# A change to a kernel

A Trainium2 kernel in Tile. Each change is traced through the code before it is run; then its result is given, and at the end why.

## The inputs

From the reference program:

~~~python
D_MODEL = 1024
BATCH = 1
SEQ = 1024
DEPTH = 2
MEM_LEN = 256
Q_BLOCK = 128
MAX_GROUPS = 8
N_BRANCHES = 4
BRANCH_WIDTH = 256
MLA_HEADS = 4
MLA_NOPE = 64
MLA_ROPE = 32
MLA_V = 64
MLA_Q_RANK = 384
MLA_KV_RANK = 256
ROPE_THETA = 10000.0
SB_HEADS = 4
SB_HEAD_DIM = 64
FOX_HEADS = 4
FOX_HEAD_DIM = 64
MEM_HEADS = 4
MEM_HEAD_DIM = 64
MERGE_RANK = 128
RMS_EPS = 1e-6
LN_EPS = 1e-5
DEEPNORM_ALPHA = (2 * DEPTH) ** 0.25
DEEPNORM_BETA = (8 * DEPTH) ** -0.25
IN_SPLITS = (
    MLA_Q_RANK,
    MLA_KV_RANK,
    MLA_ROPE,
    3 * SB_HEADS * SB_HEAD_DIM,
    3 * FOX_HEADS * FOX_HEAD_DIM,
    FOX_HEADS,
    MEM_HEADS * MEM_HEAD_DIM,
    N_BRANCHES * BRANCH_WIDTH,
    MERGE_RANK,
)
IN_WIDTH = sum(IN_SPLITS)
kernel_name = "hybrid_mla_stickbreak_fox_memory_deepnorm"
_drawn_inputs = setup_inputs
def setup_inputs(seed: int = 0) -> dict:
    key = jax.random.key(seed)
    ks = jax.random.split(key, 16)
    f32 = jnp.float32
    def nrm(k, shape, scale):
        return jax.random.normal(k, shape, f32) * scale
    x = nrm(ks[0], (BATCH, SEQ, D_MODEL), 1.0)
    mem = nrm(ks[1], (BATCH, MEM_LEN, D_MODEL), 1.0)
    offsets = jax.random.randint(ks[2], (BATCH, 1), 0, 4096, dtype=jnp.int32)
    positions = (jnp.arange(SEQ, dtype=jnp.int32)[None, :] + offsets).astype(jnp.int32)
    w_in = nrm(ks[3], (DEPTH, D_MODEL, IN_WIDTH), D_MODEL ** -0.5)
    mla_q_norm = 1.0 + nrm(ks[4], (DEPTH, MLA_Q_RANK), 0.02)
    mla_w_qb = nrm(ks[5], (DEPTH, MLA_Q_RANK, MLA_HEADS * (MLA_NOPE + MLA_ROPE)), MLA_Q_RANK ** -0.5)
    mla_kv_norm = 1.0 + nrm(ks[6], (DEPTH, MLA_KV_RANK), 0.02)
    mla_w_kvb = nrm(ks[7], (DEPTH, MLA_KV_RANK, MLA_HEADS * (MLA_NOPE + MLA_V)), MLA_KV_RANK ** -0.5)
    fox_forget_bias = jax.random.uniform(ks[8], (DEPTH, FOX_HEADS), f32, 1.0, 4.0)
    w_mem_kv = nrm(ks[9], (DEPTH, D_MODEL, 2 * MEM_HEADS * MEM_HEAD_DIM), D_MODEL ** -0.5)
    w_merge_up = nrm(ks[10], (DEPTH, MERGE_RANK, N_BRANCHES * D_MODEL), MERGE_RANK ** -0.5)
    w_branch = nrm(ks[11], (DEPTH, N_BRANCHES, BRANCH_WIDTH, D_MODEL), BRANCH_WIDTH ** -0.5 * DEEPNORM_BETA)
    w_out = nrm(ks[12], (DEPTH, D_MODEL, D_MODEL), D_MODEL ** -0.5 * DEEPNORM_BETA)
    ln_gain = 1.0 + nrm(ks[13], (DEPTH, D_MODEL), 0.02)
    ln_bias = nrm(ks[14], (DEPTH, D_MODEL), 0.02)
    return {"x": x, "mem": mem, "positions": positions, "w_in": w_in,
            "mla_q_norm": mla_q_norm, "mla_w_qb": mla_w_qb,
            "mla_kv_norm": mla_kv_norm, "mla_w_kvb": mla_w_kvb,
            "fox_forget_bias": fox_forget_bias, "w_mem_kv": w_mem_kv,
            "w_merge_up": w_merge_up, "w_branch": w_branch, "w_out": w_out,
            "ln_gain": ln_gain, "ln_bias": ln_bias}
def setup_inputs(seed=0):
    import zlib
    import numpy as np
    out = dict(_drawn_inputs(seed))
    spreads = {}
    factors = {'mem': 7.113,
     'mla_q_norm': 8.0,
     'mla_w_qb': 6.643,
     'mla_kv_norm': 8.0,
     'mla_w_kvb': 5.13,
     'fox_forget_bias': 4.014,
     'w_mem_kv': 6.679}
    for name, (base, spread) in spreads.items():
        noise = np.random.default_rng([zlib.crc32(name.encode()), seed]).standard_normal(out[name].shape)
        drawn = base * np.exp(spread * noise) if base else spread * noise
        out[name] = __import__('jax').numpy.asarray(drawn.astype(out[name].dtype))
    for name, factor in factors.items():
        out[name] = (out[name] * factor).astype(out[name].dtype)
    return out
~~~

## The kernel

This version passes the check below. Parts that the changes do not touch are left out, as marked.

~~~python
from contextlib import ExitStack
import numpy as np
import concourse.bass as bass
import concourse.tile as tile
from concourse import mybir
from concourse._compat import with_exitstack
from concourse.masks import make_identity
F32 = mybir.dt.float32
F32R = mybir.dt.float32r
I32 = mybir.dt.int32
AF = mybir.ActivationFunctionType
ALU = mybir.AluOpType
AX = mybir.AxisListType
PSUM = bass.MemoryType.PSUM
DRAM = bass.MemoryType.DRAM
P = 128
D = 1024
S = 1024
DEPTH = 2
NB = S // P
KT = D // P
MEM = 256
QR, KVR, ROPE = 384, 256, 32
HALF = 512
BIG = float(2.0**100)
ALPHA = float((2 * DEPTH) ** 0.25)
# ... lines 27 to 34 left out
TWO_PI = 2.0 * np.pi
ALL = slice(0, P)
def two_pi_parts():
    parts, rest = [], TWO_PI
    for bits in (8, 9, 10):
        e = int(np.floor(np.log2(rest)))
        q = 2.0 ** (e - bits + 1)
        c = np.floor(rest / q) * q
        parts.append(float(c))
        rest -= c
    parts.append(float(np.float32(rest)))
    return parts
@with_exitstack
def decoder_trunk(ctx: ExitStack, tc: tile.TileContext, x, mem, positions, w_in, mla_q_norm, mla_w_qb,
                  mla_kv_norm, mla_w_kvb, fox_forget_bias, w_mem_kv, w_merge_up, w_branch, w_out,
                  ln_gain, ln_bias, out, dump=None):
    nc = tc.nc
    act, dve, pool, pe = nc.scalar, nc.vector, nc.gpsimd, nc.tensor
    cp = ctx.enter_context(tc.tile_pool(name="cp", bufs=1))
    up = ctx.enter_context(tc.tile_pool(name="up", bufs=64))
    wp = ctx.enter_context(tc.tile_pool(name="wp", bufs=7))
    rp = ctx.enter_context(tc.tile_pool(name="rp", bufs=3))
    hp = ctx.enter_context(tc.tile_pool(name="hp", bufs=4))
    tp = ctx.enter_context(tc.tile_pool(name="tp", bufs=2))
    sp = ctx.enter_context(tc.tile_pool(name="sp", bufs=8))
    psc = ctx.enter_context(tc.tile_pool(name="psc", bufs=2, space=PSUM))
    pst = ctx.enter_context(tc.tile_pool(name="pst", bufs=2, space=PSUM))
    psj = ctx.enter_context(tc.tile_pool(name="psj", bufs=2, space=PSUM))
    dp = ctx.enter_context(tc.tile_pool(name="dp", bufs=1, space=DRAM))
    uid = [0]
    def nm(s):
        uid[0] += 1
        return f"{s}_{uid[0]}"
    def U(s, dt=F32R):
        return up.tile([P, HALF], dt, tag="U", name=nm(s))
    def W(s):
        return wp.tile([P, S], F32, tag="W", name=nm(s))
    def TMP(s="tmp"):
        return tp.tile([P, HALF], F32, tag="tmp", name=nm(s))
    def SM(s, n=1):
        return sp.tile([P, 16], F32, tag="sm", name=nm(s))[:, :n]
    def PJ(s="pj"):
        return psj.tile([P, HALF], F32, tag="pj", name=nm(s))
    def PT(s="pt"):
        return pst.tile([P, HALF], F32, tag="pt", name=nm(s))
    def PS(s="sc"):
        return psc.tile([P, S], F32, tag="sc", name=nm(s))
    def f(ap):
        return ap.bitcast(F32)
    def split_evac(src, h, l, scale=None):
        if scale is None:
            act.copy(h, src)
            dve.tensor_tensor(l, src, f(h), ALU.subtract)
        else:
            act.activation(h, src, AF.Copy, scale=scale)
            dve.scalar_tensor_tensor(l, src, scale, f(h), ALU.mult, ALU.subtract)
    def split_pool(src, h, l):
        pool.tensor_scalar(h, src, 1.0, 1.0, ALU.mult, ALU.mult)
        pool.tensor_tensor(l, src, f(h), ALU.subtract)
    ident = cp.tile([P, P], F32, name="ident")
    make_identity(nc, ident)
    ident_r = cp.tile([P, P], F32R, name="ident_r")
    act.copy(ident_r, ident)
    mask = cp.tile([P, S], F32, name="mask")
    pool.memset(mask, 0.0)
    pool.affine_select(mask[:, S - P:], mask[:, S - P:], [[-1, P]], ALU.is_ge, -BIG, base=0, channel_multiplier=1)
    strict = cp.tile([P, P], F32, name="strict")
    pool.memset(strict, 0.0)
    pool.affine_select(strict, strict, [[-1, P]], ALU.is_gt, -BIG, base=0, channel_multiplier=1)
    strict_r = cp.tile([P, P], F32R, name="strict_r")
    act.copy(strict_r, strict)
    ones = cp.tile([P, P], F32, name="ones")
    pool.memset(ones, 1.0)
    tri = cp.tile([P, P], F32, name="tri")
    pool.affine_select(tri, ones, [[1, P]], ALU.is_ge, 0.0, base=0, channel_multiplier=-1)
    pos_i = cp.tile([P, NB], I32, name="pos_i")
    nc.sync.dma_start(pos_i, positions.rearrange("o (b p) -> p (o b)", p=P), allow_slow_non_contiguous=True)
    pos_f = cp.tile([P, NB], F32, name="pos_f")
    dve.tensor_copy(pos_f, pos_i)
    inv = cp.tile([P, 16], F32, name="inv")
    freqs = (10000.0 ** (-np.arange(0, ROPE, 2, dtype=np.float64) / ROPE)).astype(np.float32)
    for j in range(16):
        pool.memset(inv[:, j:j + 1], float(freqs[j]))
    cosT = cp.tile([P, NB, 16], F32, name="cosT")
    sinT = cp.tile([P, NB, 16], F32, name="sinT")
    ang = wp.tile([P, NB, 16], F32, tag="W", name="ang")
    turns = wp.tile([P, NB, 16], F32, tag="W", name="turns")
# ... lines 122 to 125 left out
    for dst, shift in ((sinT, 0.0), (cosT, 0.25)):
        dve.tensor_scalar(turns, ang, float(1.0 / TWO_PI), shift, ALU.mult, ALU.add)
        dve.tensor_scalar(turns, turns, magic, 1.0, ALU.add, ALU.mult)
        dve.tensor_scalar(turns, turns, -magic, 1.0, ALU.add, ALU.mult)
        prev = ang
        for c in parts:
            dve.scalar_tensor_tensor(dst, turns, -c, prev, ALU.mult, ALU.add)
            prev = dst
        if shift:
            dve.tensor_scalar(dst, dst, float(TWO_PI * shift), 1.0, ALU.add, ALU.mult)
        dve.tensor_scalar(dst, dst, 3.1415925, -3.1415925, ALU.min, ALU.max)
        act.activation(dst, dst, AF.Sin)
    xs = dp.tile([S, D], F32, name="xs")
    ckv_d = dp.tile([S, KVR], F32, name="ckv_d")
    cq_d = dp.tile([QR, S], F32, name="cq_d")
    y_d = dp.tile([2 * KVR, S], F32, name="y_d")
    def rsqrt(dst, m, n):
        t = SM("rs_t", n)
        act.activation(t, m, AF.Ln)
        act.activation(dst, t, AF.Exp, scale=-0.5)
        dve.tensor_tensor(t, dst, dst, ALU.mult)
        dve.tensor_tensor(t, t, m, ALU.mult)
        dve.tensor_scalar(t, t, -0.5, 1.5, ALU.mult, ALU.add)
        dve.tensor_tensor(dst, dst, t, ALU.mult)
    xT = {}
    def transpose_x(half, tiles):
        for k in range(KT):
            ps = PT("xtp")
            for t in range(4):
                pe.transpose(ps[:, t * P:(t + 1) * P], tiles[t](k), ident)
            h, l = U("xTh"), U("xTl")
            split_evac(ps, h, l)
            xT[(k, half)] = (h, l)
    def wload(src, nk, c0, cols, queue=None):
        v = src.rearrange("(k p) c -> p k c", p=P)
        res = []
        per = HALF // cols
        for k0 in range(0, nk, per):
            n = min(per, nk - k0)
            raw = rp.tile([P, HALF], F32, tag="wr", name=nm("wr"))[:, :n * cols].rearrange("p (k c) -> p k c", c=cols)
            nc.sync.dma_start(raw, v[:, k0:k0 + n, c0:c0 + cols])
            wh = hp.tile([P, HALF], F32R, tag="wh", name=nm("wh"))[:, :n * cols].rearrange("p (k c) -> p k c", c=cols)
            wl = hp.tile([P, HALF], F32R, tag="wl", name=nm("wl"))[:, :n * cols].rearrange("p (k c) -> p k c", c=cols)
            split_pool(raw, wh, wl)
            for k in range(n):
                res.append((wh[:, k, :], wl[:, k, :]))
        return res
    def wload_u(src, nk, c0, cols, tag):
        res = []
        for k in range(nk):
            raw = rp.tile([P, HALF], F32, tag="wr", name=nm("wr"))[:, :cols]
            nc.sync.dma_start(raw, src[k * P:(k + 1) * P, c0:c0 + cols])
            wh, wl = U(tag + "h")[:, :cols], U(tag + "l")[:, :cols]
            split_pool(raw, wh, wl)
            res.append((wh, wl))
        return res
    def passes(ps, stat, mov, nk):
        for k in range(nk):
            (ah, al), (bh, bl) = stat[k], mov[k]
            pe.matmul(ps, ah, bh, start=k == 0, stop=False)
            pe.matmul(ps, ah, bl, start=False, stop=False)
            pe.matmul(ps, al, bh, start=False, stop=k == nk - 1)
            yield
    pending = []
    class Stream:
        def __init__(self):
            self.todo = []
            self.ready = []
        def add(self, src, nk, c0, cols=P):
            self.todo.append((src, nk, c0, cols))
        def pull(self):
            if self.todo:
                self.ready.append(wload(*self.todo.pop(0)))
        def get(self):
            if not self.ready:
                self.pull()
            r = self.ready.pop(0)
            self.pull()
            return r
    st = Stream()
    def xmov(half):
        return [xT[(k, half)] for k in range(KT)]
    def proj(evac):
        w = st.get()
        for half in range(2):
            ps = PJ()
            yield from passes(ps, w, xmov(half), KT)
            evac(ps, half)
    def stack_pair(dst, scale, order="hl"):
        def evac(ps, half):
            a, b = U("opA"), U("opB")
            for t, r0 in ((a, 0), (b, 64)):
                lo = 64 - r0
                act.activation(t[r0:r0 + 64, :], ps[r0:r0 + 64, :], AF.Copy, scale=scale)
                dve.scalar_tensor_tensor(t[lo:lo + 64, :], ps[r0:r0 + 64, :], scale, f(t[r0:r0 + 64, :]),
                                         ALU.mult, ALU.subtract)
            dst[0].append(a)
            dst[1].append(b)
        return evac
    def v_from_T(vT, nblk):
# ... lines 226 to 237 left out
        return v
    def stream_qkv(base, pair):
        for i in range(3):
            st.add(w_in_l[0], KT, base + 256 * i + pair * P)
    def pair_qkv(op, scale):
        op["q"], op["k"] = ([], []), ([], [])
        yield from proj(stack_pair(op["q"], scale))
        yield from proj(stack_pair(op["k"], 1.0))
        vT = [None, None]
        def evac(ps, half):
            vT[half] = U("vT", F32)
            act.copy(vT[half], ps)
        yield from proj(evac)
        op["v"] = v_from_T(vT, NB)
        yield
    def swapped(q, head, qg):
        s2 = tp.tile([P, 256], F32R, tag="s2", name=nm("s2"), bufs=3)
        src = q[head][qg // 2][:, (qg % 2) * 256:(qg % 2) * 256 + 256]
        nc.sync.dma_start(f(s2[0:64, :]), f(src[64:128, :]))
        nc.sync.dma_start(f(s2[64:128, :]), f(src[0:64, :]))
        return s2
    class Unit:
        def __init__(self, op, head, qg, kind, aux=None):
            self.op, self.head, self.qg, self.kind, self.aux = op, head, qg, kind, aux
            self.p = []
        def prep(self):
            self.s2 = swapped(self.op["q"], self.head, self.qg)
        def qk(self, ps, off, i, keys, w):
            op, h, qg = self.op, self.head, self.qg
            c = (qg % 2) * 256 + i * P
            s1 = op["q"][h][qg // 2][:, c:c + P]
            s2 = self.s2[:, i * P:(i + 1) * P]
            sbm = self.kind == "sb"
            for c0 in range(0, w, HALF):
                n = min(HALF, w - c0)
                o = ps[:, off + c0:off + c0 + n]
                kk = keys(c0 // HALF)[:, :n]
                last = c0 + n == w
                pe.matmul(o, s1, kk, start=True, stop=False)
                fin = self.kind != "mla" and not (sbm and last)
                pe.matmul(o, s2, kk, start=False, stop=fin)
                if self.kind == "mla":
                    pe.matmul(o, op["qpe"][h][qg // 2][:, c:c + P], op["kpe"][c0 // HALF][:, :n], start=False, stop=True)
                if sbm and last:
                    pe.matmul(ps[:, off + w - P:off + w], ident_r, strict_r, start=False, stop=True)
        def scores(self):
            op, h = self.op, self.head
            if self.kind == "mem":
                ps = PS()
                for i in range(2):
                    self.qk(ps, i * MEM, i, lambda c: op["k"][h], MEM)
                    yield
                v3 = ps[:, :HALF].rearrange("p (i k) -> p i k", i=2)
                mx = SM("mx", 2)
                dve.tensor_reduce(mx, v3, AX.X, ALU.max, negate=True)
                p = W("p")
                sm = SM("sm", 2)
                for i in range(2):
                    act.activation(p[:, i * MEM:(i + 1) * MEM], ps[:, i * MEM:(i + 1) * MEM], AF.Exp,
                                   bias=mx[:, i:i + 1], accum_out=sm[:, i:i + 1])
                dve.reciprocal(sm, sm)
                for i in range(2):
                    pool.tensor_scalar(p[:, i * MEM:(i + 1) * MEM], p[:, i * MEM:(i + 1) * MEM], sm[:, i:i + 1], 1.0,
                                       ALU.mult, ALU.mult)
                    self.p.append(p[:, i * MEM:(i + 1) * MEM])
                return
            for i in range(2):
                qb = 2 * self.qg + i
                w = (qb + 1) * P
                ps = PS()
                self.qk(ps, 0, i, lambda c: op["k"][h][c], w)
                yield
                if self.kind == "sb":
                    rt, nt, lt = W("rt"), W("nt"), W("lt")
                    rt, nt, lt = rt[:, :w], nt[:, :w], lt[:, :w]
                    act.activation(nt, ps[:, :w], AF.Abs, scale=0.5)
                    dve.tensor_scalar(rt, ps[:, :w], 0.0, 1.0, ALU.max, ALU.mult)
                    act.activation(lt, nt, AF.Exp, scale=-2.0)
                    act.activation(lt, lt, AF.Ln, bias=1.0)
                    pool.tensor_tensor(nt, rt, nt, ALU.subtract)
                    dve.tensor_tensor_scan(lt[:, ::-1], rt[:, ::-1], lt[:, ::-1], 0.0, ALU.add, ALU.add)
                    dve.scalar_tensor_tensor(nt, nt, 2.0, lt, ALU.mult, ALU.subtract)
                    act.activation(nt, nt, AF.Exp)
                    self.p.append(nt)
                    continue
                p = W("p")[:, :w]
                if self.kind == "fox":
                    ckb, c_nat, hg = self.aux()
                    pool.tensor_scalar(p, ckb[:, :w], -1.0, c_nat[:, qb, hg:hg + 1], ALU.mult, ALU.add)
                    pool.affine_select(p[:, w - P:], p[:, w - P:], [[-1, P]], ALU.is_ge, -BIG, base=0, channel_multiplier=1)
                    bias = p
                else:
                    bias = mask[:, S - w:]
                mx, sm = SM("mx"), SM("sm")
                dve.tensor_tensor_reduce(out=p, in0=ps[:, :w], in1=bias, scale=-1.0, scalar=3.0e38, op0=ALU.add,
                                         op1=ALU.min, accum_out=mx)
                act.activation(p, p, AF.Exp, bias=mx, scale=-1.0, accum_out=sm)
                dve.reciprocal(sm, sm)
                pool.tensor_scalar(p, p, sm, 1.0, ALU.mult, ALU.mult)
                self.p.append(p)
        def chunks(self):
            if self.kind == "mem":
                return [[(0, 0, 0), (1, 1, 0)]]
            g = self.qg
            return [[(2 * j, 0, 0), (2 * j + 1, 1, 0)] for j in range(g)] + [[(2 * g, 1, 0), (2 * g + 1, 0, 1)]]
        def values(self):
            chs = self.chunks()
            y = PJ("y")[:, :256]
            held = []
            def av(j):
                ph, pl = held[j]
                seq = [(b, s, q0, ph) for b, s, q0 in chs[j]] + [(b, s, q0, pl) for b, s, q0 in reversed(chs[j])]
                for n, (b, s, q0, src) in enumerate(seq):
                    pe.matmul(y[:, q0 * P:256], self.op["v"][b][:, self.head, :], src[:, s * 256 + q0 * P:s * 256 + 256],
                              start=j == 0 and n == 0, stop=j == len(chs) - 1 and n == len(seq) - 1)
            for j, ch in enumerate(chs):
                pt = PT()
                lo = HALF
                for b, s, q0 in ch:
                    for i in range(q0, 2):
                        c = s * 256 + i * P
                        lo = min(lo, c)
                        pe.transpose(pt[:, c:c + P], self.p[i][:, b * P:(b + 1) * P], ident)
                ph = tp.tile([P, HALF], F32R, tag="ph", name=nm("ph"))
                pl = tp.tile([P, HALF], F32R, tag="pl", name=nm("pl"))
                split_evac(pt[:, lo:], ph[:, lo:], pl[:, lo:])
                held.append((ph, pl))
                yield
                if j:
                    av(j - 1)
                    yield
            av(len(chs) - 1)
            yt = self.op["y"][self.qg // 2]
            c = (self.qg % 2) * 256
            r0 = 64 * self.head
            t = TMP("yc")
            act.copy(t[r0:r0 + 64, :256], y[64 - r0:128 - r0, :])
            dve.tensor_tensor(yt[r0:r0 + 64, c:c + 256], y[r0:r0 + 64, :], t[r0:r0 + 64, :256], ALU.add)
            yield
    def chain(*gens):
        for g in gens:
            yield from g
    def drain(g):
        for _ in g:
            pass
    def steps(g, n):
        for _ in range(n):
            if next(g, 0) == 0:
                return
    def run(units, filler, total):
        order = []
        for u in units:
            order.append(u)
        gaps = sum(len(u.chunks()) * 2 + 2 for u in units)
        done = [0, 0]
        def gap():
            done[0] += 1
            want = done[0] * total // gaps
            steps(filler, want - done[1])
            done[1] = want
        for u in order[:2]:
            u.prep()
        prev = None
        for i, u in enumerate(order + [None]):
            if u is not None:
                if i + 2 < len(order):
                    order[i + 2].prep()
                for _ in u.scores():
                    gap()
            if prev is not None:
                for _ in prev.values():
                    gap()
            prev = u
        drain(filler)
    w_in_l = [None]
    def x_tiles(src, half):
        tiles = []
        for t in range(4):
            hs = []
            r = (half * 4 + t) * P
            xt = W("xn")
            nc.sync.dma_start(xt, src[r:r + P, :])
            tiles.append(lambda k, xt=xt: xt[:, k * P:(k + 1) * P])
        return tiles
    for half in range(2):
        transpose_x(half, x_tiles(x[0], half))
    for layer in range(DEPTH):
        w_in_l[0] = w_in[layer]
        last_layer = layer == DEPTH - 1
        xsrc = x[0] if layer == 0 else xs
        nc.scalar.preload_act_table_set("natural_log_exp_and_others")
        wA = []
        for k in range(KT):
            raw = rp.tile([P, HALF], F32, tag="wr", name=nm("wr"))[:, :292]
            nc.sync.dma_start(raw[:, :288], w_in[layer, k * P:(k + 1) * P, QR:QR + 288])
            nc.sync.dma_start(raw[:, 288:292], w_in[layer, k * P:(k + 1) * P, FF0:FF0 + 4])
            wh, wl = U("wAh")[:, :292], U("wAl")[:, :292]
            split_pool(raw, wh, wl)
            wA.append((wh, wl))
        stream_qkv(FOX0, 0)
        st.pull()
        ckv = [U("ckv", F32).rearrange("p (b c) -> p b c", b=2) for _ in range(4)]
        kpn = tp.tile([P, NB, ROPE], F32, tag="kpn", name=nm("kpn"), bufs=1)
        fn = tp.tile([P, NB, 4], F32, tag="fn", name=nm("fn"), bufs=1)
        ssk = SM("ssk", NB)
        for b in range(NB):
            ps = PJ("pA")
            toks = [tuple(t[:, (b % 4) * P:(b % 4) * P + P] for t in xT[(k, b // 4)]) for k in range(KT)]
            drain(passes(ps[:, :292], toks, wA, KT))
# ... lines 447 to 449 left out
            junk = TMP("junk")
            dve.tensor_tensor_reduce(out=junk[:, :256], in0=ckv[b // 2][:, b % 2, :], in1=ckv[b // 2][:, b % 2, :], scale=1.0,
                                     scalar=0.0, op0=ALU.mult, op1=ALU.add, accum_out=ssk[:, b:b + 1])
        del wA
        fb = tp.tile([P, 4], F32, tag="fb", name=nm("fb"), bufs=1)
        nc.sync.dma_start(fb, fox_forget_bias[layer].partition_broadcast(P))
        for h in range(4):
            dve.tensor_scalar(fn[:, :, h], fn[:, :, h], fb[:, h:h + 1], 1.0, ALU.add, ALU.mult)
        lf = tp.tile([P, NB, 4], F32, tag="lf", name=nm("lf"), bufs=1)
        act.activation(lf, fn, AF.Abs)
        act.activation(lf, lf, AF.Exp, scale=-1.0)
        act.activation(lf, lf, AF.Ln, bias=1.0)
        dve.tensor_scalar(fn, fn, 0.0, 1.0, ALU.min, ALU.mult)
        dve.tensor_tensor(lf, fn, lf, ALU.subtract)
        ps = PT("cum")
        lff = lf.rearrange("p b h -> p (b h)")
        pe.matmul(ps[:, 0:32], tri, lff, start=True, stop=True)
        pe.matmul(ps[:, 64:96], ones, lff, start=True, stop=True)
        c_nat = tp.tile([P, NB, 4], F32, tag="cn", name=nm("cn"), bufs=1)
        pre = tp.tile([P, NB, 4], F32, tag="pre", name=nm("pre"), bufs=1)
        tot = ps[:, 64:96].rearrange("p (b h) -> p b h", h=4)
        dve.memset(pre[:, 0, :], 0.0)
        for b in range(1, NB):
            dve.tensor_tensor(pre[:, b, :], tot[:, b - 1, :], pre[:, b - 1, :], ALU.add)
        dve.tensor_tensor(c_nat, ps[:, 0:32].rearrange("p (b h) -> p b h", h=4), pre, ALU.add)
        rk = SM("rk", NB)
        dve.tensor_scalar(ssk, ssk, 1.0 / KVR, 1e-6, ALU.mult, ALU.add)
        rsqrt(rk, ssk, NB)
        for b in range(NB):
            pool.tensor_scalar(ckv[b // 2][:, b % 2, :], ckv[b // 2][:, b % 2, :], rk[:, b:b + 1], 1.0, ALU.mult, ALU.mult)
            if b % 2:
                nc.sync.dma_start(ckv_d[(b - 1) * P:(b + 1) * P, :].rearrange("(b p) c -> p b c", p=P), ckv[b // 2])
        del ckv
        rot = tp.tile([P, NB, ROPE], F32, tag="rot", name=nm("rot"), bufs=1)
        rt2 = tp.tile([P, NB, 16], F32, tag="rt2", name=nm("rt2"), bufs=1)
        def rope(dst, src, cs, sn, t, mul):
            x1, x2 = src[..., 0:16], src[..., 16:32]
            mul(dst[..., 0:16], x1, cs, ALU.mult)
            mul(t, x2, sn, ALU.mult)
            mul(dst[..., 0:16], dst[..., 0:16], t, ALU.subtract)
            mul(dst[..., 16:32], x1, sn, ALU.mult)
            mul(t, x2, cs, ALU.mult)
            mul(dst[..., 16:32], dst[..., 16:32], t, ALU.add)
        rope(rot, kpn, cosT, sinT, rt2, pool.tensor_tensor)
        def ckb_for(hg):
            ps = PS("ckp")
            for b in range(NB):
                pe.transpose(ps[:, b * P:(b + 1) * P], c_nat[:, b, hg:hg + 1].broadcast_to((P, P)), ident)
            t = W("ckb")
            act.copy(t, ps)
            return t
        def fox_units(op, pair):
            us = []
            for h in range(2):
                cell = []
                def aux(h=h, cell=cell):
                    if not cell:
                        cell.append(ckb_for(2 * pair + h))
                    return cell[0], c_nat, 2 * pair + h
                us += [Unit(op, h, g, "fox", aux) for g in range(4)]
            return us
        def new_op():
            return {"y": [U("y", F32), U("y", F32)]}
        def units(op, kind):
            return [Unit(op, h, g, kind) for h in range(2) for g in range(4)]
        ys = {}
        fox = [{}, {}]
        sb = [{}, {}]
        mr = [None, None]
        def evac_mr(ps, half):
            mr[half] = U("mr", F32)
            act.copy(mr[half], ps)
        gq = tp.tile([P, 3], F32, tag="gq", name=nm("gq"), bufs=1)
        gk = tp.tile([P, 2], F32, tag="gk", name=nm("gk"), bufs=1)
        nc.sync.dma_start(gq, mla_q_norm[layer].rearrange("(k p) -> p k", p=P), allow_slow_non_contiguous=True)
        nc.sync.dma_start(gk, mla_kv_norm[layer].rearrange("(k p) -> p k", p=P), allow_slow_non_contiguous=True)
        def cq_all():
            cq = [[None, None] for _ in range(3)]
            sq = [None, None]
            for i in range(3):
                def evac(ps, half):
                    t = U("cq", F32)
                    act.copy(t, ps)
                    cq[i][half] = t
                    if i == 0:
                        sq[half] = U("sq", F32)
                        pool.tensor_tensor(sq[half], t, t, ALU.mult)
                    else:
                        q2 = TMP("q2")
                        pool.tensor_tensor(q2, t, t, ALU.mult)
                        pool.tensor_tensor(sq[half], sq[half], q2, ALU.add)
                yield from proj(evac)
            ss = SM("ssq", NB)
            ps = PT("ssp")
            for b in range(NB):
                pe.matmul(ps[:, 2 * b:2 * b + 1], sq[b // 4][:, (b % 4) * P:(b % 4) * P + P], ones[:, 0:1], start=True, stop=True)
            dve.tensor_scalar(ss, ps[:, 0:16].rearrange("p (b t) -> p b t", t=2)[:, :, 0], 1.0 / QR, 1e-6, ALU.mult, ALU.add)
            yield
            rq = SM("rq", NB)
            rsqrt(rq, ss, NB)
            yield
            for half in range(2):
                ps = PT("rqb")
                for b in range(4):
                    c = 4 * half + b
                    pe.transpose(ps[:, b * P:(b + 1) * P], rq[:, c:c + 1].broadcast_to((P, P)), ident)
                for i in range(3):
                    t = cq[i][half]
                    dve.scalar_tensor_tensor(t, t, gq[:, i:i + 1], ps, ALU.mult, ALU.mult)
                    nc.sync.dma_start(cq_d[i * P:(i + 1) * P, half * HALF:(half + 1) * HALF], t)
                yield
        mo = [{}, {}]
        def mem_prep():
            m2 = []
            for b in range(2):
                t = W("memn")
                nc.sync.dma_start(t, mem[0, b * P:(b + 1) * P, :])
                m2.append(t)
            memT = []
            for k0 in range(0, KT, 2):
                ps = PT("mtp")
                for k in range(2):
                    for b in range(2):
                        pe.transpose(ps[:, k * 256 + b * P:k * 256 + (b + 1) * P], m2[b][:, (k0 + k) * P:(k0 + k + 1) * P], ident)
                h, l = U("memh"), U("meml")
                split_evac(ps, h, l)
                for k in range(2):
                    memT.append((h[:, k * 256:(k + 1) * 256], l[:, k * 256:(k + 1) * 256]))
                yield
            for pair in range(2):
                w = st.get()
                ps = PJ("mk")
                yield from passes(ps[:, :MEM], w, memT, KT)
                a = U("mk")
                ks = (a[:, 0:MEM], a[:, MEM:])
                for t, r0 in zip(ks, (0, 64)):
                    lo = 64 - r0
                    act.copy(t[r0:r0 + 64, :], ps[r0:r0 + 64, :MEM])
                    dve.tensor_tensor(t[lo:lo + 64, :], ps[r0:r0 + 64, :MEM], f(t[r0:r0 + 64, :]), ALU.subtract)
                mo[pair]["k"] = ks
                w = st.get()
                ps = PJ("mv")
                yield from passes(ps[:, :MEM], w, memT, KT)
                t = TMP("mvT")
                act.copy(t[:, :MEM], ps[:, :MEM])
                mo[pair]["v"] = v_from_T([t], 2)
                yield
        gt = {}
        def gate(n, pair):
            def evac(ps, half):
                t = U("gate", F32)
                act.activation(t, ps, AF.Tanh, scale=0.5)
                dve.scalar_tensor_tensor(t, t, 1.0, ps, ALU.add, ALU.mult)
                if (n, pair) in ys:
                    y = ys[(n, pair)][half]
                    pool.tensor_tensor(y, y, t, ALU.mult)
                    if n != 2:
                        r = (0 if n == 1 else KVR) + pair * P
                        nc.sync.dma_start(y_d[r:r + P, half * HALF:(half + 1) * HALF], y)
                        ys[(n, pair)][half] = None
                else:
                    gt[(n, pair, half)] = t
            yield from proj(evac)
        drain(pair_qkv(fox[0], SC64))
        stream_qkv(FOX0, 1)
        stream_qkv(SB0, 0)
        fox[0].update(new_op())
        ys[(2, 0)] = fox[0]["y"]
        run(fox_units(fox[0], 0), pair_qkv(fox[1], SC64), 49)
        fox[0].clear()
        fox[1].update(new_op())
        ys[(2, 1)] = fox[1]["y"]
        stream_qkv(SB0, 1)
        run(fox_units(fox[1], 1), pair_qkv(sb[0], SC64), 49)
        fox[1].clear()
        sb[0].update(new_op())
        ys[(1, 0)] = sb[0]["y"]
# ... lines 627 to 630 left out
        run(units(sb[0], "sb"), pair_qkv(sb[1], SC64), 49)
        sb[0].clear()
        sb[1].update(new_op())
        ys[(1, 1)] = sb[1]["y"]
        for i in range(3):
            st.add(w_in_l[0], KT, i * P)
        for pair in range(2):
            st.add(w_mem_kv[layer], KT, pair * P)
            st.add(w_mem_kv[layer], KT, 256 + pair * P)
        run(units(sb[1], "sb"), chain(proj(stack_pair(mo[0]["q"], SC64)), proj(stack_pair(mo[1]["q"], SC64)), proj(evac_mr)), 48)
        sb[1].clear()
        for n, pair in ((2, 0), (2, 1), (1, 0), (1, 1), (3, 0), (3, 1), (0, 0), (0, 1)):
            st.add(w_in_l[0], KT, GZ0 + n * 256 + pair * P)
        drain(chain(cq_all(), mem_prep()))
        nc.scalar.preload_act_table_set("exp_and_others")
        for pair in range(2):
            mo[pair].update(new_op())
        run(units(mo[0], "mem") + units(mo[1], "mem"), chain(gate(2, 0), gate(2, 1), gate(1, 0), gate(1, 1)), 64)
        for pair in range(2):
            ys[(3, pair)] = mo[pair]["y"]
            mo[pair].clear()
        drain(chain(gate(3, 0), gate(3, 1), gate(0, 0), gate(0, 1)))
        xT.clear()
        wkv_h, wkv_l = [], []
        for k in range(2):
            raw = rp.tile([P, HALF], F32, tag="wr", name=nm("wr"))
# ... lines 657 to 660 left out
            split_pool(sv, hv, lv)
            wkv_h.append(h)
            wkv_l.append(l)
        ckvT = {}
        for half in range(2):
# ... lines 666 to 680 left out
        def wsl(h, l, n, c0):
            return [(h[k][:, c0:c0 + P], l[k][:, c0:c0 + P]) for k in range(n)]
        def mla_k(pair):
            for half in range(2):
                ps = PJ()
                yield from passes(ps, wsl(wkv_h, wkv_l, 2, pair * P), [ckvT[(k, half)] for k in range(2)], 2)
                stack_pair(ml[pair]["k"], 1.0)(ps, half)
        def mla_v(pair):
            vT = []
            for half in range(2):
                ps = PJ()
                yield from passes(ps, wsl(wkv_h, wkv_l, 2, 256 + pair * P), [ckvT[(k, half)] for k in range(2)], 2)
                t = U("vT", F32)
                act.copy(t, ps)
                vT.append(t)
            ml[pair]["v"] = v_from_T(vT, NB)
            yield
        t4 = wp.tile([P, NB, 4, ROPE], F32R, tag="W", name=nm("t4"))
# ... lines 699 to 710 left out
        def mla_q(half):
# ... lines 712 to 733 left out
            for b2 in range(2):
                t4 = wp.tile([P, 2, 4, 4, ROPE], F32R, tag="W", name=nm("qt4"))
                for b in range(2):
# ... lines 737 to 739 left out
                    dve.tensor_tensor(t[:, :, 1::2, :], qb_, f(t[:, :, 0::2, :]), ALU.subtract)
                    t4s.append(t)
            yield
            for h in range(4):
# ... lines 744 to 747 left out
                act.copy(o, pt)
                qpe[h].append(o)
            yield
        drain(chain(mla_k(0), mla_v(0), mla_k(1), mla_v(1)))
        del ckvT, wkv_h, wkv_l, t4
        wq_h, wq_l = [], []
        for k in range(3):
            raw = rp.tile([P, HALF], F32, tag="wr", name=nm("wr"))
# ... lines 756 to 758 left out
            for c0, c1, d0 in ((0, 64, 0), (64, 96, 256)):
                n = 4 * (c1 - c0)
                hv, lv = (t[:, d0:d0 + n].rearrange("p (h c) -> p h c", h=4) for t in (h, l))
                split_pool(sv[:, :, c0:c1], hv, lv)
            wq_h.append(h)
            wq_l.append(l)
        drain(chain(mla_q(0), mla_q(1)))
        del wq_h, wq_l
# ... lines 767 to 771 left out
        def split_y(n):
            for pair in range(2):
                for half in range(2):
                    y = ys[(n, pair)][half]
                    if y is None:
                        y = U("y", F32)
                        r = (0 if n == 1 else KVR) + pair * P
                        nc.sync.dma_start(y, y_d[r:r + P, half * HALF:(half + 1) * HALF])
                    h, l = U("ybh"), U("ybl")
                    split_evac(y, h, l, 0.25)
                    yb[(n, pair, half)] = (h, l)
                del ys[(n, pair)]
        acc = {}
        merged = {}
        def stream_merge(n):
            for ct in range(KT):
                st.add(w_merge_up[layer], 1, n * D + ct * P)
                st.add(w_branch[layer, n], 2, ct * P)
        def merge(n, first, final):
            if first:
                for half in range(2):
                    h, l = U("mrh"), U("mrl")
                    split_evac(mr[half], h, l)
                    mr[half] = (h, l)
            split_y(n)
            for ct in range(KT):
                wu = st.get()
                wb = st.get()
                for half in range(2):
                    pg = PJ("pg")
                    drain(passes(pg, wu, [mr[half]], 1))
                    t = TMP("mg")
                    act.activation(t, pg, AF.Tanh, scale=0.5)
                    yield
                    pb = PJ("pb")
                    drain(passes(pb, wb, [yb[(n, pr, half)] for pr in range(2)], 2))
                    if first:
                        acc[(ct, half)] = U("acc", F32)
                        dve.scalar_tensor_tensor(acc[(ct, half)], t, 1.0, pb, ALU.add, ALU.mult)
                    else:
                        a = acc[(ct, half)]
                        dve.scalar_tensor_tensor(t, t, 1.0, pb, ALU.add, ALU.mult)
                        pool.tensor_tensor(a, a, t, ALU.add)
                        if final:
                            h, l = U("mgh"), U("mgl")
                            split_evac(a, h, l)
                            merged[(ct, half)] = (h, l)
                            del acc[(ct, half)]
                    yield
            for pr in range(2):
                for half in range(2):
                    del yb[(n, pr, half)]
# ... lines 824 to 827 left out
        mg = chain(merge(2, True, False), merge(1, False, False), merge(3, False, False))
        run(units(ml[0], "mla") + units(ml[1], "mla"), mg, 96)
        stream_merge(0)
        for pair in range(2):
            for half in range(2):
                y = ml[pair]["y"][half]
                pool.tensor_tensor(y, y, gt[(0, pair, half)], ALU.mult)
            ys[(0, pair)] = ml[pair]["y"]
            ml[pair].clear()
        gt.clear()
        drain(merge(0, False, True))
        del mr
        nc.scalar.preload_act_table_set("natural_log_exp_and_others")
        gb = []
        for src in (ln_gain, ln_bias):
            t = W("lnp")
            nc.sync.dma_start(t, src[layer].partition_broadcast(P))
            gb.append(t)
        stats = tp.tile([P, NB, 2, 6], F32, tag="bst", name=nm("bst"), bufs=1)
        res = {}
        nat = {}
        def ln(t):
# ... lines 850 to 856 left out
            for half in range(2):
                c = slice(half * HALF, half * HALF + HALF)
                dve.tensor_scalar(o[:, c], res[(t, half)], mv[:, 0:1], r, ALU.subtract, ALU.mult)
                del res[(t, half)]
            pool.tensor_tensor(o, o, gb[0], ALU.mult)
            dve.tensor_tensor(o, o, gb[1], ALU.add)
            dst = out[0] if last_layer else xs
            nc.sync.dma_start(dst[t * P:(t + 1) * P, :], o)
            nat[t] = o
        for col in range(2):
            wo = wload_u(w_out[layer], KT, col * HALF, HALF, "wo")
            for t in range(NB):
                xr = U("xr", F32)
                nc.sync.dma_start(xr, xsrc[t * P:(t + 1) * P, col * HALF:(col + 1) * HALF])
                ps = PJ("po")
                toks = [tuple(m[:, (t % 4) * P:(t % 4) * P + P] for m in merged[(k, t // 4)]) for k in range(KT)]
                drain(passes(ps, toks, wo, KT))
# ... lines 874 to 877 left out
                if col:
                    ln(t)
                    if t == 4 and not last_layer:
                        transpose_x(0, [lambda k, o=nat[i]: o[:, k * P:(k + 1) * P] for i in range(4)])
                        for i in range(4):
                            del nat[i]
            del wo
        if not last_layer:
            transpose_x(1, [lambda k, o=nat[i]: o[:, k * P:(k + 1) * P] for i in range(4, 8)])
        nat.clear()
        merged.clear()
_INS = ("x", "mem", "positions", "w_in", "mla_q_norm", "mla_w_qb", "mla_kv_norm", "mla_w_kvb", "fox_forget_bias",
        "w_mem_kv", "w_merge_up", "w_branch", "w_out", "ln_gain", "ln_bias")
def kernel(**inputs):
    import concourse.bacc as bacc
    from concourse.bass_utils import run_bass_kernel_spmd
    nc = bacc.Bacc("TRN2", target_bir_lowering=False, num_devices=1)
    arrays, args = {}, []
    for name in _INS:
        a = np.ascontiguousarray(inputs[name])
        arrays[f"in_{name}_dram"] = a
        args.append(nc.dram_tensor(f"in_{name}_dram", a.shape, mybir.dt.from_np(a.dtype), kind="ExternalInput").ap())
    args.append(nc.dram_tensor("out_0_dram", (1, S, D), F32, kind="ExternalOutput").ap())
    with tile.TileContext(nc) as tc:
        decoder_trunk(tc, *args)
    r = run_bass_kernel_spmd(nc, [arrays], core_ids=[0])
    return r.results[0]["out_0_dram"]
~~~

## The check

Each version is built for the chip and then run in the instruction-level simulator with its race detector on. The run must end, and the outputs must be finite and agree with the reference within bounds. A version can fail by a data race, a semaphore race, a deadlock, NaN or inf, wrong values, a read of memory that it has not written, or a refusal by the build. The simulator fills memory that was never written with NaN and refuses most reads of bytes that still belong to an earlier tile. Tile gives a tile its slot at its first write; tiles of one tag take their slots in the order in which the code first writes them, while other ready work may be reordered; a deadlock over slots is found when the kernel is built. The race detector takes semaphore waits and drains, with what follows from them, as order. Queue order serves between TensorE's matmuls and transposes, except in the row-tile case below; on another engine it does not order a compute instruction's write after an earlier compute instruction's read, whatever the distance. It also counts as data races, when nothing orders them, two engines on one PSUM bank and 32-partition quadrant, reads included; two matmuls from different row tiles of one tiling mode into one bank and quadrant; and two Pool instructions in which different Q7 cores both read or both write the same 16 partitions, the cores being counted from each operand's start partition. A wait on an engine's compute instruction covers its earlier compute instructions. Most reads of SBUF or PSUM bytes last written under another tensor's name are refused, padding included.

## Change 1, to the kernel above

~~~diff
--- before.py
+++ after.py
@@ -57,9 +57,10 @@
     hp = ctx.enter_context(tc.tile_pool(name="hp", bufs=4))
     tp = ctx.enter_context(tc.tile_pool(name="tp", bufs=2))
     sp = ctx.enter_context(tc.tile_pool(name="sp", bufs=8))
-    psc = ctx.enter_context(tc.tile_pool(name="psc", bufs=2, space=PSUM))
+    psc = ctx.enter_context(tc.tile_pool(name="psc", bufs=1, space=PSUM))
     pst = ctx.enter_context(tc.tile_pool(name="pst", bufs=2, space=PSUM))
-    psj = ctx.enter_context(tc.tile_pool(name="psj", bufs=2, space=PSUM))
+    psj = ctx.enter_context(tc.tile_pool(name="psj", bufs=3, space=PSUM))
+    psy = ctx.enter_context(tc.tile_pool(name="psy", bufs=1, space=PSUM))
     dp = ctx.enter_context(tc.tile_pool(name="dp", bufs=1, space=DRAM))
     uid = [0]
     def nm(s):
@@ -81,6 +82,22 @@
         return psc.tile([P, S], F32, tag="sc", name=nm(s))
     def f(ap):
         return ap.bitcast(F32)
+    table_load = [None]
+    table_users = []
+    def after(later, earlier):
+        tc.add_manual_dep(later.ins, earlier.ins.name,
+                          mybir.DependencyInfo(mybir.DependencyClass.NoSync, mybir.DependencyReason.DATA), reason="table")
+    def tfn(*args, **kw):
+        i = act.activation(*args, **kw)
+        if table_load[0] is not None:
+            after(i, table_load[0])
+        table_users.append(i)
+    def table(name):
+        i = act.preload_act_table_set(name)
+        for u in table_users:
+            after(i, u)
+        table_users.clear()
+        table_load[0] = i
     def split_evac(src, h, l, scale=None):
         if scale is None:
             act.copy(h, src)
@@ -134,15 +151,15 @@
         if shift:
             dve.tensor_scalar(dst, dst, float(TWO_PI * shift), 1.0, ALU.add, ALU.mult)
         dve.tensor_scalar(dst, dst, 3.1415925, -3.1415925, ALU.min, ALU.max)
-        act.activation(dst, dst, AF.Sin)
+        tfn(dst, dst, AF.Sin)
     xs = dp.tile([S, D], F32, name="xs")
     ckv_d = dp.tile([S, KVR], F32, name="ckv_d")
     cq_d = dp.tile([QR, S], F32, name="cq_d")
     y_d = dp.tile([2 * KVR, S], F32, name="y_d")
     def rsqrt(dst, m, n):
         t = SM("rs_t", n)
-        act.activation(t, m, AF.Ln)
-        act.activation(dst, t, AF.Exp, scale=-0.5)
+        tfn(t, m, AF.Ln)
+        tfn(dst, t, AF.Exp, scale=-0.5)
         dve.tensor_tensor(t, dst, dst, ALU.mult)
         dve.tensor_tensor(t, t, m, ALU.mult)
         dve.tensor_scalar(t, t, -0.5, 1.5, ALU.mult, ALU.add)
@@ -293,7 +310,7 @@
                 p = W("p")
                 sm = SM("sm", 2)
                 for i in range(2):
-                    act.activation(p[:, i * MEM:(i + 1) * MEM], ps[:, i * MEM:(i + 1) * MEM], AF.Exp,
+                    tfn(p[:, i * MEM:(i + 1) * MEM], ps[:, i * MEM:(i + 1) * MEM], AF.Exp,
                                    bias=mx[:, i:i + 1], accum_out=sm[:, i:i + 1])
                 dve.reciprocal(sm, sm)
                 for i in range(2):
@@ -312,12 +329,12 @@
                     rt, nt, lt = rt[:, :w], nt[:, :w], lt[:, :w]
                     act.activation(nt, ps[:, :w], AF.Abs, scale=0.5)
                     dve.tensor_scalar(rt, ps[:, :w], 0.0, 1.0, ALU.max, ALU.mult)
-                    act.activation(lt, nt, AF.Exp, scale=-2.0)
-                    act.activation(lt, lt, AF.Ln, bias=1.0)
+                    tfn(lt, nt, AF.Exp, scale=-2.0)
+                    tfn(lt, lt, AF.Ln, bias=1.0)
                     pool.tensor_tensor(nt, rt, nt, ALU.subtract)
                     dve.tensor_tensor_scan(lt[:, ::-1], rt[:, ::-1], lt[:, ::-1], 0.0, ALU.add, ALU.add)
                     dve.scalar_tensor_tensor(nt, nt, 2.0, lt, ALU.mult, ALU.subtract)
-                    act.activation(nt, nt, AF.Exp)
+                    tfn(nt, nt, AF.Exp)
                     self.p.append(nt)
                     continue
                 p = W("p")[:, :w]
@@ -331,7 +348,7 @@
                 mx, sm = SM("mx"), SM("sm")
                 dve.tensor_tensor_reduce(out=p, in0=ps[:, :w], in1=bias, scale=-1.0, scalar=3.0e38, op0=ALU.add,
                                          op1=ALU.min, accum_out=mx)
-                act.activation(p, p, AF.Exp, bias=mx, scale=-1.0, accum_out=sm)
+                tfn(p, p, AF.Exp, bias=mx, scale=-1.0, accum_out=sm)
                 dve.reciprocal(sm, sm)
                 pool.tensor_scalar(p, p, sm, 1.0, ALU.mult, ALU.mult)
                 self.p.append(p)
@@ -342,7 +359,7 @@
             return [[(2 * j, 0, 0), (2 * j + 1, 1, 0)] for j in range(g)] + [[(2 * g, 1, 0), (2 * g + 1, 0, 1)]]
         def values(self):
             chs = self.chunks()
-            y = PJ("y")[:, :256]
+            y = psy.tile([P, HALF], F32, tag="y", name=nm("y"))[:, :256]
             held = []
             def av(j):
                 ph, pl = held[j]
@@ -425,7 +442,7 @@
         w_in_l[0] = w_in[layer]
         last_layer = layer == DEPTH - 1
         xsrc = x[0] if layer == 0 else xs
-        nc.scalar.preload_act_table_set("natural_log_exp_and_others")
+        table("natural_log_exp_and_others")
         wA = []
         for k in range(KT):
             raw = rp.tile([P, HALF], F32, tag="wr", name=nm("wr"))[:, :292]
@@ -457,8 +474,8 @@
             dve.tensor_scalar(fn[:, :, h], fn[:, :, h], fb[:, h:h + 1], 1.0, ALU.add, ALU.mult)
         lf = tp.tile([P, NB, 4], F32, tag="lf", name=nm("lf"), bufs=1)
         act.activation(lf, fn, AF.Abs)
-        act.activation(lf, lf, AF.Exp, scale=-1.0)
-        act.activation(lf, lf, AF.Ln, bias=1.0)
+        tfn(lf, lf, AF.Exp, scale=-1.0)
+        tfn(lf, lf, AF.Ln, bias=1.0)
         dve.tensor_scalar(fn, fn, 0.0, 1.0, ALU.min, ALU.mult)
         dve.tensor_tensor(lf, fn, lf, ALU.subtract)
         ps = PT("cum")
@@ -598,7 +615,7 @@
         def gate(n, pair):
             def evac(ps, half):
                 t = U("gate", F32)
-                act.activation(t, ps, AF.Tanh, scale=0.5)
+                tfn(t, ps, AF.Tanh, scale=0.5)
                 dve.scalar_tensor_tensor(t, t, 1.0, ps, ALU.add, ALU.mult)
                 if (n, pair) in ys:
                     y = ys[(n, pair)][half]
@@ -642,7 +659,7 @@
         for n, pair in ((2, 0), (2, 1), (1, 0), (1, 1), (3, 0), (3, 1), (0, 0), (0, 1)):
             st.add(w_in_l[0], KT, GZ0 + n * 256 + pair * P)
         drain(chain(cq_all(), mem_prep()))
-        nc.scalar.preload_act_table_set("exp_and_others")
+        table("exp_and_others")
         for pair in range(2):
             mo[pair].update(new_op())
         run(units(mo[0], "mem") + units(mo[1], "mem"), chain(gate(2, 0), gate(2, 1), gate(1, 0), gate(1, 1)), 64)
@@ -801,7 +818,7 @@
                     pg = PJ("pg")
                     drain(passes(pg, wu, [mr[half]], 1))
                     t = TMP("mg")
-                    act.activation(t, pg, AF.Tanh, scale=0.5)
+                    tfn(t, pg, AF.Tanh, scale=0.5)
                     yield
                     pb = PJ("pb")
                     drain(passes(pb, wb, [yb[(n, pr, half)] for pr in range(2)], 2))
@@ -837,7 +854,7 @@
         gt.clear()
         drain(merge(0, False, True))
         del mr
-        nc.scalar.preload_act_table_set("natural_log_exp_and_others")
+        table("natural_log_exp_and_others")
         gb = []
         for src in (ln_gain, ln_bias):
             t = W("lnp")
~~~

### Trace

1. The diff in order.
 - Pools: `psc` goes from 2 to 1 buffer (tag "sc", `[P, S]` F32). `psj` goes from 2 to 3. A new pool `psy` has 1 buffer.
 - Helpers: `after`, `tfn` and `table` record NoSync edges between activations and table loads.
 - `AF.Sin` and both activations of `rsqrt` become `tfn`.
 - Exp, Ln and Tanh calls in `scores`, `lf`, `gate` and `merge` become `tfn`. Copy and Abs stay `act`.
 - `values`: `y` moves from `PJ("y")` (tag "pj") to `psy` tag "y", `[P, HALF]` F32 sliced to 256 columns.
 - The three `preload_act_table_set` calls become `table(...)`.

2. PSUM space. A `[P, 1024]` F32 tile is 4096 bytes per partition, which is 2 banks. A `[P, 512]` F32 tile is 1 bank. Before: 2·2 + 2 + 2 = 8 banks. After: 1·2 (`psc`) + 2 (`pst`) + 3 (`psj`) + 1 (`psy`) = 8 banks, or 16384 bytes of 16384. The sum fits exactly, so the allocation is not refused for space.

3. The helpers. `after(later, earlier)` calls `tc.add_manual_dep(later.ins, earlier.ins.name, ...)`. Is the edge direction consistent? Every call passes the instruction created later as the first argument: `after(i, table_load[0])` inside `tfn`, and `after(i, u)` inside `table` over users already created. All edges therefore run one way along program order, and all of them are on the ScalarE queue. A chain of edges that always points from newer to older instructions cannot close on itself.

4. Do the table edges drop any semantics? The `tfn` calls pass the same positional and keyword arguments as before, `bias` and `accum_out` included, and no caller uses a return value. For the first Sin, `table_load[0]` is None, so it only joins `table_users`. The first `table("natural_log_exp_and_others")` then follows both Sin calls and clears the list. Numerics are unchanged.

5. `y` in `psy`, one slot. In `values`, the first write is the first matmul of `av(0)`. The last reads are `act.copy(t[r0:r0 + 64, :256], y[64 - r0:128 - r0, :])` and the `dve.tensor_tensor` into `yt`. The next unit's `y` is first written in its own `av(0)`, after those reads in code. Do those reads wait on anything that a later `y` must supply? They need `t` from tag "tmp" and `yt`. `run` drains one unit's `values` before the next unit's begins, so two `y` tiles never interleave. This closes.

6. `psj` with 3 slots no longer carries `y`. The filler projections take one "pj" tile at a time: `ps = PJ()`, passes, `evac(ps, half)`. In `merge`, `pg` is read by the Tanh before `pb` is first written. Three slots are more than this needs.

7. `psc` with one slot, ordinary score loop. Trip i=0 writes `ps` through `self.qk(ps, 0, i, ...)`, yields, and then the readers run. Trip i=1 makes a new `ps`, and its first matmul waits for trip 0's readers. In the "sb" kind those readers are `act.activation(nt, ps[:, :w], AF.Abs, scale=0.5)` and the `dve.tensor_scalar` into `rt`. Neither needs trip 1's scores. "mem" makes one `ps` per unit, and its two Exp reads need only `mx`. "mla" reads `ps` once in the reduce with `bias = mask[:, S - w:]`. For these kinds a single slot only serializes.

8. The "fox" kind, first unit: pair 0, h=0, qg=0, i=0, so qb=0 and w=128. The order in code is:
 - `ps = PS()`, then `self.qk(ps, 0, i, ...)`: matmuls `s1` and `s2` write `ps`. The tile takes the only "sc" slot.
 - `yield`, during which no filler projections run yet.
 - `p = W("p")[:, :w]`, then `ckb, c_nat, hg = self.aux()`.
 The `cell` list is empty on this first call, so `cell.append(ckb_for(2 * pair + h))` runs. Its body begins with `ps = PS("ckp")`, which is the same tag "sc", and its first write is `pe.transpose(ps[:, b * P:(b + 1) * P], c_nat[...]..., ident)` with b=0.

9. Question: is the score tile free when that transpose wants the slot? Its remaining reader is `dve.tensor_tensor_reduce(out=p, in0=ps[:, :w], in1=bias, ...)`, traced after `aux()`. There `bias = p`, and `p` is written by `pool.tensor_scalar(p, ckb[:, :w], -1.0, c_nat[...], ...)`. `ckb` is the tile `t` filled by `act.copy(t, ps)` in `ckb_for`, which reads the "ckp" tile. The chain is:
 - "ckp" first transpose waits for the release of the score tile.
 - The release waits for the reduce.
 - The reduce waits for the Pool write of `p`.
 - That waits for `act.copy` into `ckb`.
 - That waits for the "ckp" transposes.
 This is a closed cycle.

10. Could a different order dissolve it? Tiles of one tag are first written in the order in which the code writes them, so "ckp" cannot take the slot ahead of the score tile, whose matmuls come first in code. Nor does an earlier call fill the cell: `fox_units` makes `cell = []` per head, and `aux` is called nowhere but after `self.qk`. `prep` only builds `s2`. With the earlier `bufs=2`, the score tile held slot 0 and "ckp" took slot 1, so the copy and then the reduce could run. That second slot is what the change removed.

11. Does the cycle depend on data or timing? No. It occurs at the very first fox unit of layer 0 and again for each head (four per layer). The slot wait is fixed by the traced program, so the scheduler runs out of ready work while the build is ordering instructions.

12. Remaining places. The PT tag keeps 2 buffers, and nothing in `values` changed there. W pressure is unaltered: `ckb` and `p` are the same tiles as before. Bank sharing between engines is unaltered too, since each tile keeps its own banks. The new `y` tile uses partitions 0–127 of one bank, is written only by TensorE and is then read by ScalarE and VectorE. Those two reads are on one bank, and Tile serializes same-bank pairs of two engines within a tensor.

13. Weighing. The table edges, the bank total and the `y` move close. The single "sc" slot is held by a score tile whose only reader needs data that passes through a second "sc" tile. That is certain on every schedule and is met while the kernel is built, ahead of any numeric or race check. The forecast is a deadlock over the `psc` slot, found at build in the first fox unit.

Verdict before the run: it deadlocks (chance of passing: 3 in 100).

### Result

The version deadlocked.

~~~text
DeadlockException: Deadlock detected!
Tile gq_2402_9966 (needed by I-9968, InstDMACopy from kernel.py::541) is waiting for a slot of tag 'gq' of pool 'tp' (bufs=1); all of that tag's slots are held by gq_119_700.
Tile gk_2403_9967 (needed by I-9969, InstDMACopy from kernel.py::542) is waiting for a slot of tag 'gk' of pool 'tp' (bufs=1); all of that tag's slots are held by gk_120_701.
Tile s2_183_1006 (needed by I-1007, InstDMACopy from kernel.py::273) is waiting for a slot of tag 's2' of pool 'tp' (bufs=3); all of that tag's slots are held by s2_157_930, s2_158_933, s2_159_936.
Tile ckp_162_943 (needed by I-944, InstMatmult from kernel.py::514) is waiting for a slot of tag 'sc' of pool 'psc' (bufs=1); all of that tag's slots are held by sc_160_939.
Tile wh_306_1522 (needed by I-1524, InstTensorScalarPtr from kernel.py::109) is waiting for a slot of tag 'wh' of pool 'hp' (bufs=4); all of that tag's slots are held by wh_174_981, wh_177_987, wh_240_1254, wh_243_1260.
Tile wr_370_1793 (needed by I-1794, InstDMACopy from kernel.py::183) is waiting for a slot of tag 'wr' of pool 'rp' (bufs=3); all of that tag's slots are held by wr_305_1520, wr_308_1526, wr_367_1787.
Tile pj_272_1385 (needed by I-1386, InstMatmult from kernel.py::202) is waiting for a slot of tag 'pj' of pool 'psj' (bufs=3); all of that tag's slots are held by pj_179_991, pj_215_1137, pj_245_1264.
If the tiles on a line above must be live at the same time, raise bufs= for their tag or give some of them another tag.
  line 918, in kernel: with tile.TileContext(nc) as tc:
~~~

## Trying a fix

Steps 8 to 10 already found it: ckp_162_943, needed by I-944, wants the one slot of tag 'sc' (bufs=1) held by sc_160_939, whose reduce needs the ckb copied from ckp. A repair must fill ckb before qk writes the score tile; this keeps bufs=1.

~~~diff
--- before.py
+++ after.py
@@ -322,4 +322,6 @@
                 qb = 2 * self.qg + i
                 w = (qb + 1) * P
+                if self.kind == "fox":
+                    self.aux()
                 ps = PS()
                 self.qk(ps, 0, i, lambda c: op["k"][h][c], w)
~~~

The first fox trip now writes ckp, copies it to ckb and frees the slot before the score matmuls; later calls find cell filled. W tiles keep their first-write order, with at most 6 of 7 live at the head change, and PSUM stays at 8 banks. The s2, pj, wh, wr, gq and gk waits look like consequences. The remaining risk is a hidden fault in the table edges or in a left-out line. Chance of passing: 88 in 100.

The patched version passed the check.

The pass confirms that the early `self.aux()` cures the deadlock with the one "sc" slot kept; the patched version was not run on a chip. It gives up no part of the change. Two phrases are too wide. "A repair must fill ckb before qk writes" overlooks a second "sc" slot, which would take two banks from the other PSUM pools and was not tried. "later calls find cell filled" fails at each head's first call, since `fox_units` sets `cell = []` per head.

## Why change 1 failed

A tile's slot is free only after its last reader, and tiles of one tag get slots in the code's order of first writes. With one slot, a reader may therefore not depend on a later tile of that tag. The single slot comes from `psc` at `bufs=1`; `bufs=2` gave "ckp" a slot of its own before the change.

On a chip. The build stops while the instructions are being ordered, so no program exists and nothing reaches a chip.

The trace in hindsight. The forecast was right. Steps 8 and 9 decided it and hold: step 8 found `PS("ckp")` requested while the score tile was held, and step 9 closed the loop. Recounts agree: 2 + 2 + 3 + 1 = 8 banks, w=128 in the first unit, and four `cell` lists per layer. The patched version passed with the same pools and table edges, so neither was a second cause. Step 6 did not foresee the 'pj' line in the message, but the patched version also has three such slots, so that wait followed from the stall. The verdict used no left-out line.

To carry over. When a change cuts a tag's `bufs` to 1, look between each tile's first write and its last reader for a helper, especially one run lazily on first use, that requests another tile of that tag. If that reader depends on the helper's result, the build deadlocks.
